# A change to a kernel

A Trainium2 kernel in Tile. Each change is traced through the code before it is run; then its result is given, and at the end why.

## The inputs

From the reference program:

~~~python
D_MODEL = 1024
BATCH = 1
SEQ = 512
DEPTH = 2
CHUNK = 64
Q_BLOCK = 128
N_MIXERS = 2
MEM_LEN = 256
MEM_WIDTH = D_MODEL // 4
MEM_HEADS = 4
MEM_HEAD_DIM = MEM_WIDTH // MEM_HEADS
TOKEN_WIDTH = D_MODEL - MEM_WIDTH
MIX_WIDTH = TOKEN_WIDTH + MEM_WIDTH
DIFF_HEAD_DIM = 64
DIFF_HEADS = TOKEN_WIDTH // (2 * DIFF_HEAD_DIM)
DIFF_PROJ = 3 * TOKEN_WIDTH + MEM_WIDTH
GLA_HEADS = 4
GLA_V_DIM = TOKEN_WIDTH // GLA_HEADS
GLA_K_DIM = GLA_V_DIM // 2
GLA_GATE_RANK = 16
GLA_GATE_TAU = 16.0
GLA_PROJ = 2 * GLA_HEADS * GLA_K_DIM + 2 * TOKEN_WIDTH + GLA_GATE_RANK + MEM_WIDTH
REL_BUCKETS = 32
REL_MAX_DIST = 128
D_FF = ((8 * D_MODEL // 3 + 127) // 128) * 128
CONV_WIDTH = 3
EPS = 1e-6
N_DIFF_LAYERS = (DEPTH + N_MIXERS - 1) // N_MIXERS
N_GLA_LAYERS = DEPTH // N_MIXERS
kernel_name = 'hybrid_diffattn_gla_memxattn_convffn'
_drawn_inputs = setup_inputs
def setup_inputs(seed: int = 0) -> dict:
    key = jax.random.key(seed)
    ks = jax.random.split(key, 21)
    f32 = jnp.float32
    def nrm(k, shape, scale):
        return jax.random.normal(k, shape, f32) * scale
    def gain(k, shape):
        return 1.0 + 0.05 * jax.random.normal(k, shape, f32)
    return {
        'x': nrm(ks[0], (BATCH, SEQ, D_MODEL), 1.0),
        'mem': nrm(ks[1], (BATCH, MEM_LEN, D_MODEL), 1.0),
        'rel_bias': nrm(ks[2], (REL_BUCKETS, DIFF_HEADS), 0.5),
        'attn_norm': gain(ks[3], (DEPTH, D_MODEL)),
        'ffn_norm': gain(ks[4], (DEPTH, D_MODEL)),
        'mem_norm': gain(ks[5], (DEPTH, D_MODEL)),
        'w_in_diff': nrm(ks[6], (N_DIFF_LAYERS, D_MODEL, DIFF_PROJ), D_MODEL ** -0.5),
        'diff_qk_norm': gain(ks[7], (N_DIFF_LAYERS, 2, DIFF_HEAD_DIM)),
        'diff_lambda': nrm(ks[8], (N_DIFF_LAYERS, 4, DIFF_HEAD_DIM), 0.1),
        'diff_out_norm': gain(ks[9], (N_DIFF_LAYERS, 2 * DIFF_HEAD_DIM)),
        'w_in_gla': nrm(ks[10], (N_GLA_LAYERS, D_MODEL, GLA_PROJ), D_MODEL ** -0.5),
        'gla_gate_w': nrm(ks[11], (N_GLA_LAYERS, GLA_GATE_RANK, GLA_HEADS * GLA_K_DIM), GLA_GATE_RANK ** -0.5),
        'gla_gate_b': nrm(ks[12], (N_GLA_LAYERS, GLA_HEADS * GLA_K_DIM), 0.1),
        'gla_out_norm': gain(ks[13], (N_GLA_LAYERS, GLA_V_DIM)),
        'w_mem_kv': nrm(ks[14], (DEPTH, D_MODEL, 2 * MEM_WIDTH), D_MODEL ** -0.5),
        'mem_qk_norm': gain(ks[15], (DEPTH, 2, MEM_HEAD_DIM)),
        'w_out': nrm(ks[16], (DEPTH, MIX_WIDTH, D_MODEL), MIX_WIDTH ** -0.5),
        'w_up': nrm(ks[17], (DEPTH, D_MODEL, 2 * D_FF), D_MODEL ** -0.5),
        'conv_w': nrm(ks[18], (DEPTH, CONV_WIDTH, 2 * D_FF), CONV_WIDTH ** -0.5),
        'conv_b': nrm(ks[19], (DEPTH, 2 * D_FF), 0.02),
        'w_down': nrm(ks[20], (DEPTH, D_FF, D_MODEL), D_FF ** -0.5),
    }
def setup_inputs(seed=0):
    import zlib
    import numpy as np
    out = dict(_drawn_inputs(seed))
    spreads = {}
    factors = {'mem_norm': 8.0,
     'gla_gate_b': 3.493,
     'gla_out_norm': 12.316,
     'mem_qk_norm': 8.0,
     'conv_b': 2.956}
    for name, (base, spread) in spreads.items():
        noise = np.random.default_rng([zlib.crc32(name.encode()), seed]).standard_normal(out[name].shape)
        drawn = base * np.exp(spread * noise) if base else spread * noise
        out[name] = __import__('jax').numpy.asarray(drawn.astype(out[name].dtype))
    for name, factor in factors.items():
        out[name] = (out[name] * factor).astype(out[name].dtype)
    return out
~~~

## The kernel

This version passes the check below. Parts that the changes do not touch are left out, as marked.

~~~python
import math
from bisect import bisect
from collections import deque
from contextlib import ExitStack
from itertools import cycle
import concourse.bass as bass
import concourse.tile as tile
from concourse import mybir
from concourse._compat import with_exitstack
F32 = mybir.dt.float32
F32R = mybir.dt.float32r
I32 = mybir.dt.int32
AF = mybir.ActivationFunctionType
ALU = mybir.AluOpType
AX = mybir.AxisListType
PSUM = bass.MemoryType.PSUM
DRAM = bass.MemoryType.DRAM
D = 1024
S = 512
KT = D // 128
NB = S // 128
MEM = 256
DFF = 2816
NJ = 2 * DFF // 128
EPS = 1e-6
LAM_INIT = 0.8 - 0.6 * math.exp(-0.3 * 0)
WTILE = 1024
HALVES = (6, 5)
XS = 36
WB = 6
STEPS, FILL = (8, 16), (4.65, 1.95, 1.8)
TOGETHER = (((0, 2), (0, 0)), ((0, 3),), ((0, 1), (1, 1)), ((1, 2), (1, 0)), ((1, 3),))
NT = 3 * len(TOGETHER)
PREPARE, FINISH = {4: 2, 6: 3, 9: 4, 11: 5}, {6: 0, 8: 1, 11: 2, 13: 3, 16: 4}
MLOGITS, MVALUES = {2: 0, 3: 1, 5: 2, 6: 3}, {5: 0, 8: 1}
K8 = tuple(range(KT))
C4 = tuple(range(4))
PASS = ([[(c, (0, 1, 6, 7, 2)) for c in C4], [(c, (3, 4, 5)) for c in C4]],
        [[(c, (0, 1, 2, 6, 7)) for c in (0, 1, 2)] + [(3, (0, 1, 2))],
         [(c, (3, 4, 5)) for c in (0, 1, 2)] + [(3, (6, 7, 3, 4, 5))]])
def _pieces():
    plan = []
    def piece(key, name, i, ks, *ranges):
        plan.append((key, name, i, ks, ranges))
    for l in range(2):
        if l == 0:
            w = "w_in_diff"
            piece(("qk", 0), w, 0, K8, (0, 256), (768, 1024))
            piece(("vm", 0), w, 0, K8, (1536, 1792), (2304, 2560))
            piece(("kv", 0), "w_mem_kv", 0, K8, (0, 512))
            piece(("qk", 1), w, 0, K8, (256, 512), (1024, 1280))
            piece(("v", 1), w, 0, K8, (1792, 2304))
            piece(("qk", 2), w, 0, K8, (512, 768), (1280, 1536))
            piece(("kv", 1), "w_mem_kv", 1, K8, (0, 512))
        else:
            w = "w_in_gla"
            piece(("gm", 1), w, 0, K8, (2304, 2576))
            for c in range(5):
                piece(("g", c), w, 0, K8, (512 * c, min(512 * c + 512, 2304)))
        for i, part in enumerate(PASS[l]):
            for c, ks in part:
                piece(("o", l, i, c), "w_out", l, ks, (256 * c, 256 * c + 256))
        base = 0
        for nq in HALVES:
            for q in range(base, base + nq):
                piece(("ua", l, q), "w_up", l, K8, (256 * q, 256 * q + 256))
                piece(("ug", l, q), "w_up", l, K8, (DFF + 256 * q, DFF + 256 * q + 256))
            for c in range(4):
                piece(("dn", l, base, c), "w_down", l, tuple(range(2 * base, 2 * base + 2 * nq)),
                      (256 * c, 256 * c + 256))
            base += nq
    return plan
def _blocks():
    out = []
    for key, name, i, ks, ranges in _pieces():
        w = sum(b - a for a, b in ranges)
        step = WTILE // w
        out.append([(name, i, ks[j:j + step], ranges, w) for j in range(0, len(ks), step)])
    return out
class Filler:
    def __init__(self):
        self.q = deque()
        self.credit = 0.0
    def add(self, cost, fn):
        self.q.append((cost, fn))
    def mark(self, name):
        self.q.append((0.0, name))
    def _pop(self):
        cost, fn = self.q.popleft()
        if isinstance(fn, str):
            return fn
        fn()
        self.credit -= cost
        return None
    def fill(self, us):
        self.credit = min(self.credit, 0.0) + us
        while self.q and (self.credit > 0 or isinstance(self.q[0][1], str)):
            self._pop()
    def need(self, name):
        if any(fn == name for _, fn in self.q):
            credit = self.credit
            while self._pop() != name:
                pass
            self.credit = credit
    def flush(self):
        while self.q:
            self._pop()
        self.credit = 0.0
@with_exitstack
def trunk(ctx, tc, head_d, x_t, mem_t, wpack, cols_a_d, cols_d, conv_d, gate_d, rel_bias, diff_lambda, consts, onehot, out):
    nc = tc.nc
    mm = nc.tensor.matmul
    V, A, G = nc.vector, nc.scalar, nc.gpsimd
    perm = ctx.enter_context(tc.tile_pool(name="perm", bufs=1))
    xs = ctx.enter_context(tc.tile_pool(name="xs", bufs=1))
    wp = ctx.enter_context(tc.tile_pool(name="wp", bufs=2))
    cp = ctx.enter_context(tc.tile_pool(name="cp", bufs=4))
    ps = ctx.enter_context(tc.tile_pool(name="ps", bufs=2, space=PSUM))
    dr = ctx.enter_context(tc.tile_pool(name="dr", bufs=1, space=DRAM))
    ctx.enter_context(tc.manual_schedule(engines={mybir.EngineType.PE}))
    def bank(tag):
        return ps.tile([128, 512], F32, name=f"ps_{tag}", tag=tag)
    def xtile():
        return xs.tile([128, S], F32, name="xt", tag="xs", bufs=XS)
    def split_tiles(pool=None, tag="xs", bufs=XS):
        pool = pool or xs
        return (pool.tile([128, S], F32R, name=tag + "h", tag=tag, bufs=bufs),
                pool.tile([128, S], F32R, name=tag + "l", tag=tag, bufs=bufs))
    def small(name, bufs=None):
        return cp.tile([128, 16], F32, name=name, tag=name, bufs=bufs)
    def blk(b, w=128):
        return slice(w * b, w * b + w)
    C = perm.tile([128, 512], F32, name="C")
    ident = C[:, 0:128]
    MP, MF = C[:, 128:256].bitcast(I32), C[:, 256:384].bitcast(I32)
    ones = C[:, 384:512]
    eps = perm.tile([128, 1], F32, name="eps")
    V.memset(eps, EPS)
    def transpose(dst, src):
        n = src.shape[0]
        nc.tensor.transpose(dst, src, ident[:n, :n])
    fed = {}
    def in_turn(ins, *behind):
        key = "A" if ins.ins.engine == mybir.EngineType.Activation else "V"
        if fed:
            for prev in (fed.get(key),) + behind:
                if prev is not None:
                    tc.add_manual_dep(ins.ins, prev.ins.name, mybir.DependencyInfo(
                        mybir.DependencyClass.NoSync, mybir.DependencyReason.DATA), reason="in turn")
            fed[key] = ins
        return ins
    def tables(name):
        tc.keep_in_program_order(A.preload_act_table_set(name))
    def newton(v, y, t):
        in_turn(V.tensor_mul(t, y, y))
        V.scalar_tensor_tensor(t, t, -0.5, v, op0=ALU.mult, op1=ALU.mult)
        V.scalar_tensor_tensor(y, t, 1.5, y, op0=ALU.add, op1=ALU.mult)
# ... lines 158 to 174 left out
    at = [0]
    def split_weights(c, raw, hi, lo, pin=()):
        ins = A.copy(hi[:, c], raw[:, c]), V.tensor_sub(lo[:, c], raw[:, c], hi[:, c].bitcast(F32))
        if fed:
            in_turn(ins[0], fed.get("exp"))
            in_turn(ins[1], fed.get("sum"))
        else:
            for i in pin:
                tc.keep_in_program_order(ins[i])
    def raw_tile():
        return wp.tile([128, WTILE], F32, name="raw", tag="raw", bufs=3)
    def load_raw(raw, n):
        nc.sync.dma_start(raw[:, :n], wpack[at[0], :, :n])
        at[0] += 1
        return raw
# ... lines 190 to 192 left out
    def ahead():
        while len(raw_q) < 3 and done[0] + len(raw_q) < len(order):
            _, n, w = order[done[0] + len(raw_q)]
            raw_q.append(load_raw(raw_tile(), n * w))
    def make_block(raws=None, pin=()):
# ... lines 198 to 206 left out
        hi, lo = (wp.tile([128, WTILE], F32R, name=t, tag=t, bufs=WB) for t in ("whi", "wlo"))
# ... lines 208 to 211 left out
    used = [0]
    def weights(key, by_block=False):
        i = used[0]
        assert plan[i][0] == key, (plan[i][0], key)
        limit = first_of[i] + WB if by_block else first_of[min(i + 2, len(plan))]
        while done[0] < min(max(limit, first_of[i + 1]), len(order)):
            make_block()
        used[0] += 1
        parts, made[i] = made[i], None
        return parts
    def freed(i, k):
        if k in [sum(len(b[2]) for b in blocks[i][:j + 1]) - 1 for j in range(len(blocks[i]))] and done[0] < len(order):
            make_block(pin=(0, 1))
    def split(hi, lo, src, gain, turn=False):
        ins = (A.activation(hi, src, AF.Copy, scale=gain),
               V.scalar_tensor_tensor(lo, src, gain, hi.bitcast(F32), op0=ALU.mult, op1=ALU.subtract))
        if turn:
            in_turn(ins[0])
            in_turn(ins[1])
    F = Filler()
    def gemm(sh, sl, nb, key, w, evac, hook=None):
        got, open_ = [], {}
        piece = [q[0] for q in plan].index(key)
        def unit(b, k0, k1):
            if not got:
                got.extend(weights(key, True))
            if k0 == 0:
                open_[b] = bank("mm")[:, :w]
            p = open_[b]
            for k in range(k0, k1):
                hi, lo = got[k]
                mm(p, sh[k][:, blk(b)], hi, start=k == 0, stop=False)
                mm(p, sh[k][:, blk(b)], lo, start=False, stop=False)
                mm(p, sl[k][:, blk(b)], hi, start=False, stop=k == KT - 1)
                if b == nb - 1:
                    freed(piece, k)
            if k1 == KT:
                if hook is not None and b == 0:
                    hook()
                evac(b, open_.pop(b))
        for b in range(nb):
            for k in range(0, KT, 2):
                F.add(6 * w / 2370.0, lambda b=b, k=k: unit(b, k, k + 2))
    def product(p, parts, n, pairs, ids=None):
        ids = range(len(parts)) if ids is None else ids
        first, last = (ids[0], ids[-1]) if len(ids) == len(parts) else (0, len(parts) - 1)
        for i in ids:
            (hi, lo), (bh, bl) = parts[i], pairs[i]
            mm(p, hi[:, blk(n)], bh, start=i == first, stop=False)
            mm(p, hi[:, blk(n)], bl, start=False, stop=False)
            mm(p, lo[:, blk(n)], bh, start=False, stop=i == last)
    xT = [None] * KT
    xh, xl = [None] * KT, [None] * KT
    xres = dr.tile([KT, 128, S], F32, name="xres")
    bias_d = dr.tile([6, 640], F32, name="bias_d")
    cols_a = perm.tile([128, 32], F32, name="cols_a")
    cols = perm.tile([128, 26], F32, name="cols")
    cv = [perm.tile([128, 4, NJ], F32, name=f"cv{l}") for l in range(2)]
    nlam = perm.tile([128, 1], F32, name="nlam")
    kmT = [None, perm.tile([128, 2, MEM], F32, name="kmT1")]
    vm = [None, perm.tile([128, 2, MEM], F32, name="vm1")]
    r_x = perm.tile([128, 3, 4], F32, name="r_x")
    r_mem = perm.tile([128, 2], F32, name="r_mem")
    def col(i, t=cols):
        return t[:, i:i + 1]
# ... lines 277 to 284 left out
    def group_norm(pool, y, nb, ng, d, on_dve=False):
        ss = small("ss")
        for b in range(0, nb, 2):
            sq = xtile()[:, :2 * ng * d]
            A.activation(sq, y[:, b:b + 2].rearrange("p b n -> p (b n)"), AF.Square)
            V.reduce_sum(ss[:, b * ng:(b + 2) * ng], sq.rearrange("p (g d) -> p g d", d=d), axis=AX.X)
        r = rsqrt(ss[:, :nb * ng], nb * ng, 1.0 / d, on_dve)
        yv = y.rearrange("p b (g d) -> p (b g) d", d=d)
        V.tensor_mul(yv, yv, r.unsqueeze(2).to_broadcast([128, nb * ng, d]))
    def bias_rows(rb, oh, bs):
        for c in (slice(0, 512), slice(512, 640)):
            n = c.stop - c.start
            p = bank("lg")
            mm(p[:6, :n], rb, oh[:, c], start=True, stop=True)
            V.tensor_copy(bs[c.start // 512], p[:6, :n])
    def lam(lv, lp):
        l2 = small("l2", 1)[:, :2]
        lv4 = lv.rearrange("p (a c b) -> p a c b", a=2, c=2)
        V.tensor_mul(lp, lv4[:, :, 0], lv4[:, :, 1])
        V.reduce_sum(l2, lp, axis=AX.X)
        A.activation(l2, l2, AF.Exp)
        V.scalar_tensor_tensor(nlam, l2[:, 1:2], -LAM_INIT, l2[:, 0:1], op0=ALU.add, op1=ALU.subtract)
    tables("natural_log_exp_and_others")
    memT = [xtile() for _ in range(4)]
    first = [bank("mm"), bank("mm"), bank("sm"), bank("sm")]
    def squares(src, acc):
        sq = xtile()
        A.activation(sq, src, AF.Square)
        if acc[0] is not None:
            V.tensor_add(sq, sq, acc[0])
        acc[0] = sq
    def token_rsqrt(tag, sq, nb, y, on_dve=False):
        p = bank(tag)
        for b in range(nb):
            mm(p[:, b:b + 1], sq[:, blk(b)], ones[:, 0:1], start=True, stop=True)
        return rsqrt(p[:, :nb], nb, 1.0 / D, on_dve, y=y)
    def small_vectors():
        for c in (c_dq, c_mq(0), c_mq(1)):
            V.tensor_scalar_mul(c, c, 0.125)
        V.tensor_scalar_mul(c_do, c_do, 1.0 - LAM_INIT)
        for t in range(3):
            V.tensor_scalar_mul(c_go(t), c_go(t), 0.5)
        lam(lv, xtile()[:, 0:128].rearrange("p (a b) -> p a b", a=2))
    E = mybir.EngineType
    load = nc.sync.dma_start
    with tc.tile_pool(name="ini", bufs=1) as ip, tc.manual_schedule(engines={E.Activation, E.DVE, E.Pool, E.SP}):
        idle = ip.tile([128, 512], F32, name="idle")
        rb = ip.tile([32, 6], F32, name="rb")
        oh = ip.tile([32, 640], F32, name="oh")
# ... lines 334 to 339 left out
        raws = [ip.tile([128, WTILE], F32, name=f"raw{i}") for i in range(4)]
        for t in (blk(0, S // 2), blk(1, S // 2)):
            A.dma_start(raws[0][:, t], wpack[0, :, t])
        head = ip.tile([128, 32 + S], F32, name="head")
# ... lines 344 to 351 left out
        at[0] = 4
# ... lines 353 to 358 left out
        parts, acc, split_w = [], [None], [None]
        made.append(parts)
        done[0] = 4
        def operands(k):
            if k % 2 == 0:
                split_w[0] = [wp.tile([128, WTILE], F32R, name=n, tag=n, bufs=WB) for n in ("whi", "wlo")]
            c = blk(k % 2, S)
            hi, lo = split_w[0]
            xh[k], xl[k] = split_tiles()
            if k == 0:
                for t in (blk(0, S // 2), blk(1, S // 2)):
                    V.tensor_copy(hi[:, t], raws[0][:, t])
                V.tensor_sub(lo[:, c], raws[0][:, c], hi[:, c].bitcast(F32))
                for t in (blk(0, S // 2), blk(1, S // 2)):
                    split(xh[0][:, t], xl[0][:, t], xT[0][:, t], col(0, head))
            else:
                split(xh[k], xl[k], xT[k], col(k, head))
                split_weights(c, raws[k // 2], hi, lo)
            parts.append((hi[:, c], lo[:, c]))
            squares(xT[k], acc)
        operands(0)
        for k in range(KT):
# ... lines 381 to 386 left out
            if k == KT - 2:
                for j in range(4):
                    if j == 3:
                        token_rsqrt("lg", acc[0], NB, r_x[:, 0])
                    make_block(second)
                weights(("qk", 0), True)
                small_vectors()
                for c in range(2):
                    load(bias_d[:, 512 * c:min(512 * c + 512, 640)], bs[c])
            hi, lo = parts[k]
            terms = (xh[k], hi), (xh[k], lo), (xl[k], hi)
            full, left, right = slice(0, S), blk(0, S // 2), blk(1, S // 2)
            todo = [(b, i, full) for b in range(NB) for i in range(3)]
            if k == 0:
                todo = [(0, 0, left), (1, 0, left), (0, 0, right), (1, 0, right)] + sorted(
                    [u for u in todo if u[:2] not in ((0, 0), (1, 0))], key=lambda u: u[1])
            for b, i, t in todo:
                xp, w = terms[i]
                mm(first[b][:, t], xp[:, blk(b)], w[:, t], start=k == 0 and i == 0 and t is not right,
                   stop=k == KT - 1 and i == 2)
    load(C[:, 0:384], consts[:, 0:384])
    for i in range(4):
        load(memT[i], mem_t[i])
    for l in range(2):
        load(cv[l].rearrange("p a b -> p (a b)"), conv_d[l])
    mem_acc = [None]
    def mem_squares():
        for i in range(4):
            squares(memT[i], mem_acc)
        sq = mem_acc[0]
        V.tensor_add(sq[:, 0:256], sq[:, 0:256], sq[:, 256:512])
    def mem_kv(l):
        hs, ls = [None] * KT, [None] * KT
        km = [None]
        def operands(ks=range(KT)):
            if l == 0:
                mem_squares()
            if km[0] is None:
                km[0] = xtile().rearrange("p (b n) -> p b n", b=2)
            for k in ks:
                if k % 2 == 0:
                    mh, ml = split_tiles()
                c = blk(k % 2, 256)
                hs[k], ls[k] = mh[:, c], ml[:, c]
                split(hs[k], ls[k], memT[k // 2][:, c], c_mem(l, k))
        def ev(b, p):
            in_turn(A.activation(km[0][:, b], p[:, :256], AF.Copy, scale=r_mem[:, b:b + 1]))
            in_turn(A.activation(vm[l][:, b], p[:, 256:], AF.Copy, scale=r_mem[:, b:b + 1]))
        def keys(tag="lg"):
            F.need(f"kv{l}")
            p = bank(tag)
            for hp in range(2):
                for b in range(2):
                    transpose(p[:, 256 * hp + 128 * b:256 * hp + 128 * b + 128], km[0][:, b, blk(hp)])
            in_turn(A.activation(kmT[l].rearrange("p a b -> p (a b)"), p, AF.Copy, scale=c_mk(l)))
        gemm(hs, ls, 2, ("kv", l), 512, ev,
             (lambda: token_rsqrt("lg", mem_acc[0], 2, r_mem)) if l == 0 else None)
        F.add(0.0, lambda: group_norm(None, km[0], 2, 4, 64))
        F.mark(f"kv{l}")
        return operands, keys
    class MemAttn:
        def __init__(self, pool, l, qm, mix, on_dve):
            self.pool, self.l, self.qm, self.mix, self.on_dve = pool, l, qm, mix, on_dve
            self.live = {}
        def norm(self):
            group_norm(self.pool, self.qm, NB, 4, 64, self.on_dve)
        def queries(self):
            self.qT = [xtile() for _ in range(2)]
            for hp in range(2):
                p = bank("tp")
                for b in range(NB):
                    transpose(p[:, blk(b)], self.qm[:, b, blk(hp)])
                in_turn(A.activation(self.qT[hp], p, AF.Copy, scale=c_mq(self.l)))
        def logits(self, *blocks):
            banks = [(bank(tag), bank(tag)) for _, tag in zip(blocks, ("lg", "sm"))]
            for b, pl in zip(blocks, banks):
                for hp in range(2):
                    for j in range(2):
                        hh = blk(j, 64)
                        mm(pl[j][:, blk(hp, 256)], self.qT[hp][hh, blk(b)], kmT[self.l][hh, hp], start=True, stop=True)
            for b, pl in zip(blocks, banks):
                self.softmax(b, pl)
        def softmax(self, b, pl):
            sm, rc = small("smm")[:, :4], small("rcm")[:, :4]
            for j in range(2):
                nm = small("nmm")
                in_turn(V.tensor_reduce(nm[:, :2], pl[j].rearrange("p (a b) -> p a b", a=2), axis=AX.X, op=ALU.max,
                                        negate=True))
                pe = xtile()
                for hp in range(2):
                    A.activation(pe[:, blk(hp, 256)], pl[j][:, blk(hp, 256)], AF.Exp, bias=nm[:, hp:hp + 1],
                                 accum_out=sm[:, 2 * j + hp:2 * j + hp + 1])
                V.reciprocal(rc[:, blk(j, 2)], sm[:, blk(j, 2)])
                pv = pe.rearrange("p (a b) -> p a b", a=2)
                V.tensor_mul(pv, pv, rc[:, blk(j, 2)].unsqueeze(2).to_broadcast([128, 2, 256]))
                self.live[2 * b + j] = pe
        def turn(self, u):
            pe = self.live[u]
            pt = bank("tp")
            for t in range(4):
                transpose(pt[:, blk(t)], pe[:, blk(t)])
            pT = xtile()
            in_turn((V.tensor_copy if self.l or u % 2 == 0 else A.copy)(pT, pt))
            self.live[u] = pT
        def values(self, pair):
            if pair == 0:
                for hp in range(2):
                    self.mix[6 + hp] = split_tiles() if self.l else split_tiles(self.pool, "mx", 4)
            po = bank("sm")
            for b in range(2):
                pT = [self.live.pop(2 * (2 * pair + b) + j) for j in range(2)]
                for hp in range(2):
                    for kb in range(2):
                        for j in range(2):
                            mm(po[blk(j, 64), blk(2 * hp + b)], vm[self.l][:, kb, blk(2 * hp + j, 64)],
                               pT[j][:, blk(2 * hp + kb)], start=kb == 0, stop=kb == 1)
            for hp in range(2):
                mh, ml = self.mix[6 + hp]
                split(mh[:, blk(pair, 256)], ml[:, blk(pair, 256)], po[:, blk(hp, 256)], 1.0, True)
    def diff_layer(pool, mix, acc):
        r = r_x[:, 0]
        qm = pool.tile([128, NB, MEM], F32, name="qm", bufs=1)
        kmT[0] = pool.tile([128, 2, MEM], F32, name="kmT0", bufs=1)
        vm[0] = pool.tile([128, 2, MEM], F32, name="vm0", bufs=1)
        v0 = pool.tile([128, NB, 256], F32, name="v0", bufs=1)
        v12 = pool.tile([128, NB, 512], F32, name="v12", bufs=1)
        vs = [v0, v12[:, :, 0:256], v12[:, :, 256:512]]
        qk = {}
        def halves(d0, d1):
            def ev(b, p):
                in_turn(A.activation(d0[:, b], p[:, :256], AF.Copy, scale=r[:, b:b + 1]))
                in_turn(A.activation(d1[:, b], p[:, 256:], AF.Copy, scale=r[:, b:b + 1]))
            return ev
        def project_qk(pr):
            qk[pr] = (pool.tile([128, NB, 256], F32, name="qs", bufs=1),
                      pool.tile([128, NB, 256], F32, name="ks", bufs=1))
            gemm(xh, xl, NB, ("qk", pr), 512, halves(*qk[pr]))
            F.mark(f"qk{pr}")
        heads, pairs, scales = {}, {}, []
        def norms(pr, i):
            F.need(f"qk{pr}")
            group_norm(pool, qk[pr][i], NB, 4, 64)
        def prepare(h):
            pr, j = divmod(h, 2)
            t2 = []
            for src, g, nm in zip(qk[pr], (c_dq, c_dk), ("qT", "kT")):
                dst = pool.tile([128, S], F32, name=nm, bufs=3)
                p = bank("tp")
                for b in range(NB):
                    transpose(p[:, blk(b)], src[:, b, blk(j)])
                in_turn(A.activation(dst, p, AF.Copy, scale=g))
                t2.append(dst)
            if j == 0:
                pairs[pr] = dict(s2=small("smd").rearrange("p (m b) -> p m b", b=8), nm=small("nmd"), rc=small("rcd"))
            heads[h] = dict(q=t2[0], k=t2[1], v=vs[pr], j=j, left=NB)
        live = {}
        def members(t):
            pr, s = divmod(t, len(TOGETHER))
            out, at = [], 0
            for j, i in TOGETHER[s]:
                out.append((2 * pr + j, i, 4 * j + i, at))
                at += 128 * (i + 1)
            return pr, out, at
        def bias(h):
            bt = heads[h]["bt"] = pool.tile([128, S], F32, name="bt", bufs=2)
            src = bass.AP(tensor=bias_d.tensor, offset=bias_d[h].offset + 1, ap=[[1, 128], [1, 512]])
            nc.sync.dma_start(bt, src)
            G.memset(bt[0:64, 0:64], -1e30)
        def logits(t):
            pr, group, _ = members(t)
            P = pairs[pr]
            s2, nm, rc = P["s2"], P["nm"], P["rc"]
            for h, _, _, _ in group:
                if "bt" not in heads[h]:
                    bias(h)
            pls = bank("lg"), bank("lg")
            for h, i, _, at in group:
                nk = 128 * (i + 1)
                cuts = (0, nk) if i == 0 else (0, nk // 2, nk)
                for k0, k1 in zip(cuts, cuts[1:]):
                    for m in range(2):
                        hh = blk(m, 64)
                        mm(pls[m][:, at + k0:at + k1], heads[h]["q"][hh, blk(i)], heads[h]["k"][hh, k0:k1],
                           start=True, stop=True)
            e = xtile(), xtile()
            for m in range(2):
                for h, i, g, at in group:
                    c = slice(at, at + 128 * (i + 1))
                    n1 = nm[:, 8 * m + g:8 * m + g + 1]
                    in_turn(V.tensor_tensor_reduce(
                        out=e[m][:, c], in0=pls[m][:, c], in1=heads[h]["bt"][:, 127 + 128 * i::-1], scale=-1.0,
                        scalar=1e38, op0=ALU.add, op1=ALU.min, accum_out=n1))
                    fed["exp"] = A.activation(e[m][:, c], e[m][:, c], AF.Exp, scale=-1.0, bias=n1,
                                              accum_out=s2[:, m, g:g + 1])
            ids = sorted(g for _, _, g, _ in group)
            step = max(ids[-1] - ids[0], 1)
            b, lr = slice(ids[0], ids[-1] + 1, step), slice(8 + ids[0], 9 + ids[-1], step)
            V.reciprocal(rc[:, b], s2[:, 1, b])
            V.scalar_tensor_tensor(rc[:, lr], rc[:, b], nlam, s2[:, 0, b], op0=ALU.mult, op1=ALU.mult)
            for _, i, g, at in group:
                c = slice(at, at + 128 * (i + 1))
                fed["sum"] = V.scalar_tensor_tensor(e[1][:, c], e[1][:, c], rc[:, 8 + g:9 + g], e[0][:, c],
                                                    op0=ALU.mult, op1=ALU.add)
            live[t] = e[1]
        def turn(t):
            _, _, n = members(t)
            pt = bank("tp")
            for c in range(0, n, 128):
                transpose(pt[:, c:c + 128], live[t][:, c:c + 128])
            wT = xtile()
            in_turn(A.copy(wT[:, :n], pt[:, :n]))
            live[t] = wT
        def values(t):
            pr, group, _ = members(t)
            wT = live.pop(t)
            for h, i, _, at in group:
                H = heads[h]
                if "po" not in H:
                    F.need(f"v{pr}")
                    H["po"] = bank("sm")
                for kb in range(i + 1):
                    mm(H["po"][:, blk(i)], wT[:, at + 128 * kb:at + 128 * kb + 128], H["v"][:, kb, blk(H["j"])],
                       start=kb == 0, stop=kb == i)
                H["left"] -= 1
                if H["left"] == 0:
                    output(h, pairs[pr]["s2"][:, 0, 4 * H["j"]:4 * H["j"] + NB])
        def output(h, s0):
            po = heads[h]["po"]
            rs, ss, sq = small("rs0")[:, :NB], small("ss")[:, :NB], xtile()
            V.reciprocal(rs, s0)
            for b in range(NB):
                in_turn(A.activation(sq[:, blk(b)], po[:, blk(b)], AF.Square, scale=rs[:, b:b + 1],
                                     accum_out=ss[:, b:b + 1]))
            y, close = rsqrt(ss, NB, 1.0 / 128, later=True)
            def scale():
                close()
                V.tensor_mul(rs, rs, y)
                o = heads[h]["o"] = pool.tile([128, NB, 128], F32, name="o", bufs=2)
                in_turn(V.tensor_mul(o, po.rearrange("p (b d) -> p b d", d=128),
                                     rs.unsqueeze(2).to_broadcast([128, NB, 128])))
            scales.append(scale)
        def finish(h):
            p = bank("tp")
            for b in range(NB):
                transpose(p[:, blk(b)], heads[h]["o"][:, b])
            mh, ml = split_tiles()
            split(mh, ml, p, c_do, True)
            mix[h] = (mh, ml)
        qk[0] = (pool.tile([128, NB, 256], F32, name="qs", bufs=1),
                 pool.tile([128, NB, 256], F32, name="ks", bufs=1))
        ev = halves(*qk[0])
        for b in range(NB):
            ev(b, first[b])
        norms(0, 0)
        norms(0, 1)
        gemm(xh, xl, NB, ("vm", 0), 512, halves(v0, qm))
        F.mark("v0")
        ops0, keys0 = mem_kv(0)
        F.fill(12.0)
        prepare(0)
        F.fill(2.5)
        prepare(1)
        ops0()
        F.fill(5.0)
        ma = MemAttn(pool, 0, qm, mix, False)
        fed["on"] = None
        for t in range(NT + 3):
            if t == 0:
                project_qk(1)
                gemm(xh, xl, NB, ("v", 1), 512, lambda b, p: in_turn(A.activation(
                    v12[:, b], p, AF.Copy, scale=r[:, b:b + 1])))
                F.mark("v1")
                project_qk(2)
            if t == 4:
                ops1, keys1 = mem_kv(1)
            if 4 <= t < 8:
                ops1((2 * t - 8, 2 * t - 7))
            if t == 2:
                keys0("tp")
            if t == 14:
                keys1("tp")
            if t == 10:
                load_x(x_t)
                out_proj(0, mix, 0, None)
            if t == 16:
                rest = out_proj(0, mix, 1, acc, 5)
            f = FILL[bisect(STEPS, t)]
            new = t == 5
            if t in PREPARE and t > 4:
                prepare(PREPARE[t])
            if t < NT and not new:
                logits(t)
            if t in FINISH:
                finish(FINISH[t])
            if 0 <= t - 2 < NT:
                values(t - 2)
            if t < NT and new:
                logits(t)
            F.fill(f)
            if 0 <= t - 1 < NT:
                turn(t - 1)
            while scales:
                scales.pop()()
            if t - 1 in MLOGITS:
                ma.turn(2 * MLOGITS[t - 1])
            if t in MVALUES:
                ma.values(MVALUES[t])
            if t in MLOGITS:
                ma.logits(MLOGITS[t])
            if t == NT + 2:
                F.flush()
            if t == 0:
                F.need("v0")
                ma.norm()
            F.fill(f / 2)
            if t == 4:
                prepare(PREPARE[t])
            if t in (3, 7):
                norms((t + 1) // 4, 0)
                norms((t + 1) // 4, 1)
            F.fill(f / 2)
            if t - 1 in MLOGITS:
                ma.turn(2 * MLOGITS[t - 1] + 1)
            if t == 1:
                ma.queries()
            if t == NT + 2:
                finish(5)
        fed.clear()
        rest()
        F.flush()
    def gla_layer(pool, mix, acc):
        r = r_x[:, 2]
        qm = pool.tile([128, NB, MEM], F32, name="qm", bufs=1)
        q = pool.tile([128, NB, 384], F32, name="q", bufs=1)
        k = pool.tile([128, NB, 384], F32, name="k", bufs=1)
        v = pool.tile([128, NB, 768], F32, name="gv", bufs=1)
        rr = pool.tile([128, NB, 768], F32, name="rr", bufs=1)
        gl = pool.tile([128, NB, 16], F32, name="gl", bufs=1)
        gl3, gw3 = split_tiles()
        gl3, gw3 = gl3[:96], gw3[:96, :384]
        rq, rh = small("rq", 2), small("rh", 1)
        def scales():
            token_rsqrt("sm", acc[0], NB, r_x[:, 2], True)
            V.tensor_scalar_mul(rq[:, :NB], r, 96.0 ** -0.5)
            V.tensor_scalar_mul(rh[:, :NB], r, 0.5)
        def copy(dst, src, b, sc=r):
            A.activation(dst, src, AF.Copy, scale=sc[:, b:b + 1])
        def ev_gl(b, p):
            copy(gl[:, b], p[:, :16], b)
            copy(qm[:, b], p[:, 16:], b)
        def ev_r(b, p, off, w):
            th = xtile()[:, :w]
            d = rr[:, b, off:off + w]
            A.activation(th, p, AF.Tanh, scale=rh[:, b:b + 1])
            copy(d, p, b)
            V.scalar_tensor_tensor(d, th, 1.0, d, op0=ALU.add, op1=ALU.mult)
        def ev0(b, p):
            copy(q[:, b], p[:, :384], b, rq)
            copy(k[:, b, :128], p[:, 384:], b)
        def ev1(b, p):
            copy(k[:, b, 128:], p[:, :256], b)
            copy(v[:, b, :256], p[:, 256:], b)
        gemm(xh, xl, NB, ("gm", 1), 272, ev_gl, scales)
        F.flush()
        gemm(xh, xl, NB, ("g", 0), 512, ev0)
        gemm(xh, xl, NB, ("g", 1), 512, ev1)
        F.mark("qk")
        gemm(xh, xl, NB, ("g", 2), 512, lambda b, p: copy(v[:, b, 256:], p, b))
        F.mark("v")
        gemm(xh, xl, NB, ("g", 3), 512, lambda b, p: ev_r(b, p, 0, 512))
        F.mark("r0")
        gemm(xh, xl, NB, ("g", 4), 256, lambda b, p: ev_r(b, p, 512, 256))
        F.mark("r1")
        ma = MemAttn(pool, 1, qm, mix, True)
        G.memset(gl3.bitcast(F32), 1.0)
        G.memset(gl3[32:64].bitcast(F32), 0.0)
# ... lines 763 to 767 left out
        V.tensor_sub(gw3[64:96], gw[64:96], gw3[64:96].bitcast(F32))
        F.fill(1.0)
        p = bank("tp")
        for b in range(NB):
            transpose(p[:16, blk(b)], gl[:, b])
# ... lines 773 to 781 left out
        for h in range(4):
# ... lines 783 to 789 left out
            sums.append(pool.tile([96, S], F32, name=f"gs{h}", bufs=1))
# ... lines 791 to 826 left out
        def products(h):
# ... lines 828 to 834 left out
            x = qx[h] = pool.tile([96, NB, 192], F32, name="qx", bufs=2)
# ... lines 836 to 842 left out
        def scores(h):
            pp = bank("lg")
            for b in range(NB):
                mm(pp[:, blk(b)], ke[:, blk(b)], qi[:, blk(b)], start=True, stop=True)
            V.copy_predicated(sv, MF.unsqueeze(1).to_broadcast([128, NB, 128]),
                              pp.rearrange("p (b n) -> p b n", b=NB))
        def past_scores(h, b2):
            pp = bank("lg")
            for b in (2 * b2, 2 * b2 + 1):
                mm(pp[:, blk(b % 2, 192)], ki[:, blk(b)], qx[h][:, b], start=True, stop=True)
            pv = pp[:, :384].rearrange("p (b c n) -> p b c n", b=2, c=3)
            V.copy_predicated(
                sv[:, 2 * b2:2 * b2 + 2].rearrange("p b (c n) -> p b c n", c=2),
                MP.rearrange("p (c n) -> p c n", c=2).unsqueeze(1).to_broadcast([128, 2, 2, 64]), pv[:, :, 0:3:2])
            A.copy(sv[0:64, 2 * b2:2 * b2 + 2, 64:128], pv[0:64, :, 1])
        def turn_keys(h):
            pt = bank("tp")
            for b in range(3):
                transpose(pt[:, blk(b, 96)], ed[:, blk(b)])
            kd[h] = pool.tile([128, 3, 96], F32, name="kd", bufs=1)
            A.copy(kd[h].rearrange("p b d -> p (b d)"), pt[:, :288])
        state = {}
        def states(h, b2):
# ... lines 866 to 871 left out
            for b in bs:
                sl = p[:96, blk(b % 2, 192)]
                sn = pool.tile([96, 192], F32, name="st", bufs=4)
# ... lines 875 to 879 left out
        def outputs(h, b2):
            hv = blk(h, 192)
            if b2 == 0:
                o_[h] = pool.tile([128, NB, 192], F32, name="go", bufs=2)
            po = bank("sm")
            for b in (2 * b2, 2 * b2 + 1):
                oc = blk(b % 2, 192)
                mm(po[:, oc], s[:, blk(b)], v[:, b, hv], start=True, stop=b == 0)
                if b:
                    mm(po[:, oc], qx[h][:, b, 0:128], state[b - 1], start=False, stop=True)
            A.copy(o_[h][:, 2 * b2:2 * b2 + 2].rearrange("p b d -> p (b d)"), po[:, :384])
        def gate(pair):
            F.need(f"r{pair}")
            for h in (2 * pair, 2 * pair + 1):
                V.tensor_mul(rr[:, :, blk(h, 192)], rr[:, :, blk(h, 192)], o_[h])
        def finish(pair):
            for t in range(3 * pair, 3 * pair + 3):
                p = bank("tp")
                for b in range(NB):
                    transpose(p[:, blk(b)], rr[:, b, blk(t)])
                mh, ml = split_tiles()
                split(mh, ml, p, c_go(t % 3))
                mix[t] = (mh, ml)
                F.fill(1.2)
        decays(0)
        F.need("qk")
        F.fill(2.5)
        products(0)
        F.fill(2.5)
        f = 3.6
        for h in range(4):
            scores(h)
            past_scores(h, 0)
            F.fill(f)
            past_scores(h, 1)
            turn_keys(h)
            if h < 3:
                decays(h + 1)
            F.fill(f)
            states(h, 0)
            states(h, 1)
            if h < 3:
                products(h + 1)
            F.fill(f)
            if h == 2:
                gate(0)
            outputs(h, 0)
            outputs(h, 1)
            group_norm(pool, o_[h], NB, 1, 192, True)
            F.fill(f)
            if h == 2:
                finish(0)
                load_x(xres)
                out_proj(1, mix, 0, None)
        gate(1)
        F.fill(5.6)
        finish(1)
        F.flush()
    def load_x(src):
        for k in range(KT):
            xT[k] = xtile()
            nc.sync.dma_start(xT[k], src[k])
    def update(n, p, gain, acc):
        in_turn(V.tensor_add(xT[n], xT[n], p))
        if gain is None:
            return
        xh[n], xl[n] = split_tiles()
        split(xh[n], xl[n], xT[n], gain(n))
        squares(xT[n], acc)
    def out_proj(l, mix, part, acc, late=None):
        got, kk = {}, dict(PASS[l][part])
        turns = cycle(("mm", "mm", "sm", "sm") if late is not None else ("mm", "sm") if acc else ("mm",))
        def unit(n, i):
            c, ks = n // 2, kk[n // 2]
            if i == 0:
                if c not in got:
                    got[c] = weights(("o", l, part, c))
                got["p", n] = bank(next(turns))
            p = got["p", n]
            product(p, got[c], n % 2, [mix[k] for k in ks], (i,))
            if i == len(ks) - 1:
                update(n, p, None if acc is None else (lambda k: c_ffn(l, k)), acc)
        def give(units):
            for u in units:
                F.add(0.65, lambda u=u: unit(*u))
        units = [(2 * c + n, i) for c, ks in PASS[l][part] for n in range(2) for i in range(len(ks))]
        if (l, part) == (0, 0):
            units[:10] = sorted(units[:10], key=lambda u: u[1] // 2)
        if late is None:
            return give(units)
        early = [u for u in units if u[0] < 4 and kk[u[0] // 2][u[1]] != late]
        give([u for u in early if u[0] < 3])
        return lambda: give([u for u in early if u[0] == 3] + [u for u in units if u not in early])
    def ffn(pool, l, acc):
        rB = pool.tile([128, S], F32, name="rB", bufs=1)
        us = [pool.tile([128, S + 128], F32, name=f"u{i}", bufs=1)[:, :S + 2] for i in range(4)]
        for u in us:
            G.memset(u[:, 0:2], 0.0)
        nu = [0]
        def up(parts, n):
            i = nu[0]
            nu[0] += 1
            p = bank("mm" if i % 4 < 2 else "sm")
            product(p, parts, n, list(zip(xh, xl)))
            return p, us[i % 4]
        def conv(p, u, j):
            V.tensor_mul(u[:, 2:], p, rB)
            c = pool.tile([128, S], F32, name="cvo", bufs=6)
            A.activation(c, u[:, 2:], AF.Identity, scale=cv[l][:, 2, j:j + 1], bias=cv[l][:, 3, j:j + 1])
            V.scalar_tensor_tensor(c, u[:, 1:S + 1], cv[l][:, 1, j:j + 1], c, op0=ALU.mult, op1=ALU.add)
            V.scalar_tensor_tensor(c, u[:, 0:S], cv[l][:, 0, j:j + 1], c, op0=ALU.mult, op1=ALU.add)
            return c
        def row_scales(sq):
            p = bank("tp")
            mm(p, ones, sq, start=True, stop=True)
            v, t = xtile(), xtile()
            A.activation(rB, p, AF.Ln, scale=1.0 / D, bias=eps)
            V.tensor_scalar(v, p, 1.0 / D, EPS, op0=ALU.mult, op1=ALU.add)
            A.activation(rB, rB, AF.Exp, scale=-0.5)
            newton(v, rB, t)
        base = 0
        for half, nq in enumerate(HALVES):
            mids = []
            for q in range(base, base + nq):
                wa = weights(("ua", l, q))
                wg = None
                for n in range(2):
                    ua = up(wa, n)
                    wg = wg or weights(("ug", l, q))
                    if q == 0 and n == 0:
                        row_scales(acc[0])
                    ug = up(wg, n)
                    ca = conv(*ua, 2 * q + n)
                    cg = conv(*ug, 22 + 2 * q + n)
                    A.activation(cg, cg, AF.Silu)
                    V.tensor_mul(ca, ca, cg)
                    mh, ml = split_tiles() if len(mids) < 5 else split_tiles(pool, "mid", 18)
                    A.copy(mh, ca)
                    V.tensor_sub(ml, ca, mh.bitcast(F32))
                    mids.append((mh, ml))
            last = half == 1
            if last and l == 0:
                tables("natural_log_exp_and_others")
            acc2 = [None]
            for c in range(4):
                pn = bank("lg"), bank("tp")
                parts = weights(("dn", l, base, c))
                for n in range(2):
                    product(pn[n], parts, n, mids)
                for n in range(2):
                    if last and l == 1 and c == 3 and n == 1:
                        for t, queue in ((blk(0, S // 2), nc.sync), (blk(1, S // 2), nc.scalar)):
                            V.tensor_add(xT[7][:, t], xT[7][:, t], pn[n][:, t])
# ... lines 1033 to 1041 left out
    acc = None
    for l in range(2):
        with tc.tile_pool(name=f"at{l}", bufs=2) as pool:
# ... lines 1045 to 1052 left out
        with tc.tile_pool(name=f"ff{l}", bufs=2) as pool:
# ... lines 1054 to 1057 left out
    same = (i[:, None] // 64) == (i[None, :] // 64)
# ... lines 1059 to 1070 left out
def kernel(**inputs):
# ... lines 1072 to 1079 left out
    def wide(a, n):
        return a.reshape(n, 128).T
    blocks = [b for piece in _blocks() for b in piece]
    wpack = np.zeros((len(blocks), 128, WTILE), np.float32)
    for i, (name, l, ks, ranges, w) in enumerate(blocks):
# ... lines 1085 to 1107 left out
    for name, a in layouts.items():
        a = np.ascontiguousarray(a)
        arrays[f"in_{name}_dram"] = a
        args.append(nc.dram_tensor(f"in_{name}_dram", a.shape, mybir.dt.from_np(a.dtype),
                                   kind="ExternalInput").ap())
    args.append(nc.dram_tensor("out_0_dram", (KT, 128, S), F32, kind="ExternalOutput").ap())
# ... lines 1114 to 1118 left out
~~~

## The check

Each version is built for the chip and then run in the instruction-level simulator with its race detector on. The run must end, and the outputs must be finite and agree with the reference within bounds. A version can fail by a data race, a semaphore race, a deadlock, NaN or inf, wrong values, a read of memory that it has not written, or a refusal by the build. The simulator fills memory that was never written with NaN and refuses most reads of bytes that still belong to an earlier tile. Tile gives a tile its slot at its first write; tiles of one tag take their slots in the order in which the code first writes them, while other ready work may be reordered; a deadlock over slots is found when the kernel is built.

## Change 1, to the kernel above

~~~diff
--- before.py
+++ after.py
@@ -28,14 +28,14 @@
 HALVES = (6, 5)
 XS = 36
 WB = 6
-STEPS, FILL = (8, 16), (4.65, 1.95, 1.8)
+STEPS, FILL = (8, 11, 16), (3.25, 3.4, 2.1, 2.2)
 TOGETHER = (((0, 2), (0, 0)), ((0, 3),), ((0, 1), (1, 1)), ((1, 2), (1, 0)), ((1, 3),))
 NT = 3 * len(TOGETHER)
-PREPARE, FINISH = {4: 2, 6: 3, 9: 4, 11: 5}, {6: 0, 8: 1, 11: 2, 13: 3, 16: 4}
-MLOGITS, MVALUES = {2: 0, 3: 1, 5: 2, 6: 3}, {5: 0, 8: 1}
+PREPARE, FINISH = {4: 2, 5: 3, 9: 4, 11: 5}, {6: 0, 8: 1, 11: 2, 13: 3, 16: 4}
+MLOGITS, MVALUES = {13: 0, 14: 1, 15: 2, 16: 3}, {16: 0}
 K8 = tuple(range(KT))
 C4 = tuple(range(4))
-PASS = ([[(c, (0, 1, 6, 7, 2)) for c in C4], [(c, (3, 4, 5)) for c in C4]],
+PASS = ([[(c, (0, 1, 2)) for c in C4], [(c, (3, 4, 6, 7, 5)) for c in C4]],
         [[(c, (0, 1, 2, 6, 7)) for c in (0, 1, 2)] + [(3, (0, 1, 2))],
          [(c, (3, 4, 5)) for c in (0, 1, 2)] + [(3, (6, 7, 3, 4, 5))]])
 def _pieces():
@@ -46,11 +46,11 @@
         if l == 0:
             w = "w_in_diff"
             piece(("qk", 0), w, 0, K8, (0, 256), (768, 1024))
-            piece(("vm", 0), w, 0, K8, (1536, 1792), (2304, 2560))
+            piece(("v", 0), w, 0, K8, (1536, 2048))
+            piece(("qk", 1), w, 0, K8, (256, 512), (1024, 1280))
             piece(("kv", 0), "w_mem_kv", 0, K8, (0, 512))
-            piece(("qk", 1), w, 0, K8, (256, 512), (1024, 1280))
-            piece(("v", 1), w, 0, K8, (1792, 2304))
             piece(("qk", 2), w, 0, K8, (512, 768), (1280, 1536))
+            piece(("vm", 2), w, 0, K8, (2048, 2560))
             piece(("kv", 1), "w_mem_kv", 1, K8, (0, 512))
         else:
             w = "w_in_gla"
@@ -419,9 +419,9 @@
         hs, ls = [None] * KT, [None] * KT
         km = [None]
         def operands(ks=range(KT)):
-            if l == 0:
-                mem_squares()
             if km[0] is None:
+                if l == 0:
+                    mem_squares()
                 km[0] = xtile().rearrange("p (b n) -> p b n", b=2)
             for k in ks:
                 if k % 2 == 0:
@@ -508,9 +508,9 @@
         qm = pool.tile([128, NB, MEM], F32, name="qm", bufs=1)
         kmT[0] = pool.tile([128, 2, MEM], F32, name="kmT0", bufs=1)
         vm[0] = pool.tile([128, 2, MEM], F32, name="vm0", bufs=1)
-        v0 = pool.tile([128, NB, 256], F32, name="v0", bufs=1)
-        v12 = pool.tile([128, NB, 512], F32, name="v12", bufs=1)
-        vs = [v0, v12[:, :, 0:256], v12[:, :, 256:512]]
+        v01 = pool.tile([128, NB, 512], F32, name="v01", bufs=1)
+        v2 = pool.tile([128, NB, 256], F32, name="v2", bufs=1)
+        vs = [v01[:, :, 0:256], v01[:, :, 256:512], v2]
         qk = {}
         def halves(d0, d1):
             def ev(b, p):
@@ -602,7 +602,7 @@
             for h, i, _, at in group:
                 H = heads[h]
                 if "po" not in H:
-                    F.need(f"v{pr}")
+                    F.need(f"v{pr // 2 * 2}")
                     H["po"] = bank("sm")
                 for kb in range(i + 1):
                     mm(H["po"][:, blk(i)], wT[:, at + 128 * kb:at + 128 * kb + 128], H["v"][:, kb, blk(H["j"])],
@@ -639,41 +639,39 @@
             ev(b, first[b])
         norms(0, 0)
         norms(0, 1)
-        gemm(xh, xl, NB, ("vm", 0), 512, halves(v0, qm))
+        gemm(xh, xl, NB, ("v", 0), 512, lambda b, p: A.activation(v01[:, b], p, AF.Copy, scale=r[:, b:b + 1]))
         F.mark("v0")
-        ops0, keys0 = mem_kv(0)
         F.fill(12.0)
         prepare(0)
         F.fill(2.5)
         prepare(1)
-        ops0()
-        F.fill(5.0)
+        F.flush()
         ma = MemAttn(pool, 0, qm, mix, False)
         fed["on"] = None
         for t in range(NT + 3):
             if t == 0:
                 project_qk(1)
-                gemm(xh, xl, NB, ("v", 1), 512, lambda b, p: in_turn(A.activation(
-                    v12[:, b], p, AF.Copy, scale=r[:, b:b + 1])))
-                F.mark("v1")
+                ops0, keys0 = mem_kv(0)
                 project_qk(2)
-            if t == 4:
+                gemm(xh, xl, NB, ("vm", 2), 512, halves(v2, qm))
+                F.mark("v2")
                 ops1, keys1 = mem_kv(1)
-            if 4 <= t < 8:
-                ops1((2 * t - 8, 2 * t - 7))
-            if t == 2:
+            if t < 4:
+                ops0((2 * t, 2 * t + 1))
+            if 8 <= t < 12:
+                ops1((2 * t - 16, 2 * t - 15))
+            if t == 12:
                 keys0("tp")
-            if t == 14:
-                keys1("tp")
-            if t == 10:
+            if t == 12:
                 load_x(x_t)
                 out_proj(0, mix, 0, None)
             if t == 16:
+                keys1("tp")
                 rest = out_proj(0, mix, 1, acc, 5)
             f = FILL[bisect(STEPS, t)]
             new = t == 5
-            if t in PREPARE and t > 4:
-                prepare(PREPARE[t])
+            if t == 11:
+                prepare(5)
             if t < NT and not new:
                 logits(t)
             if t in FINISH:
@@ -694,20 +692,23 @@
             if t in MLOGITS:
                 ma.logits(MLOGITS[t])
             if t == NT + 2:
-                F.flush()
-            if t == 0:
-                F.need("v0")
+                ma.turn(7)
+            if t == 11:
+                F.need("v2")
                 ma.norm()
             F.fill(f / 2)
-            if t == 4:
+            if t in (4, 5, 9):
                 prepare(PREPARE[t])
-            if t in (3, 7):
-                norms((t + 1) // 4, 0)
-                norms((t + 1) // 4, 1)
+            if t in (3, 8):
+                norms((t + 2) // 5, 0)
+                norms((t + 2) // 5, 1)
             F.fill(f / 2)
-            if t - 1 in MLOGITS:
+            if t == NT + 2:
+                ma.values(1)
+                F.flush()
+            elif t - 1 in MLOGITS:
                 ma.turn(2 * MLOGITS[t - 1] + 1)
-            if t == 1:
+            if t == 12:
                 ma.queries()
             if t == NT + 2:
                 finish(5)
@@ -948,7 +949,7 @@
         squares(xT[n], acc)
     def out_proj(l, mix, part, acc, late=None):
         got, kk = {}, dict(PASS[l][part])
-        turns = cycle(("mm", "mm", "sm", "sm") if late is not None else ("mm", "sm") if acc else ("mm",))
+        turns = cycle(("mm", "mm", "lg", "lg") if l == 0 and late is not None else ("mm", "mm", "sm", "sm") if late is not None else ("mm", "sm") if acc else ("mm",))
         def unit(n, i):
             c, ks = n // 2, kk[n // 2]
             if i == 0:
@@ -963,11 +964,11 @@
             for u in units:
                 F.add(0.65, lambda u=u: unit(*u))
         units = [(2 * c + n, i) for c, ks in PASS[l][part] for n in range(2) for i in range(len(ks))]
-        if (l, part) == (0, 0):
-            units[:10] = sorted(units[:10], key=lambda u: u[1] // 2)
         if late is None:
             return give(units)
         early = [u for u in units if u[0] < 4 and kk[u[0] // 2][u[1]] != late]
+        if l == 0:
+            early.sort(key=lambda u: u[1] > 1)
         give([u for u in early if u[0] < 3])
         return lambda: give([u for u in early if u[0] == 3] + [u for u in units if u not in early])
     def ffn(pool, l, acc):
~~~

### Trace

1. The diff, in order.
 - `STEPS, FILL`: filler time per trip becomes 3.25 for t<8, 3.4 for t=8..10, 2.1 for 11..15, 2.2 from 16.
 - `PREPARE`, `MLOGITS`, `MVALUES`: head 3 is prepared at t=5; memory logits run at 13..16, values(0) at 16.
 - `PASS`: pass 0 takes operands 0,1,2; pass 1 takes 3,4,6,7,5.
 - `_pieces`: order becomes qk0, v0 (512 wide), qk1, kv0, qk2, vm2, kv1.
 - `operands`: `mem_squares` only once, on the first call.
 - `v01`, `v2` replace `v0`, `v12`; `need` names become v0 and v2.
 - Before the loop, `F.flush()` replaces the last fill; kv0 moves into the loop.
 - Loop: queue order, `ops0`, `ops1`, `keys0`, `keys1`, `load_x`, `prepare`, `norms`, the memory turns and values(1) move.
 - `out_proj`: layer 0 late pass cycles tags mm, mm, lg, lg; `early` is sorted.

2. Weight order. `weights` asserts `plan[i][0] == key`. Consumption follows the filler queue: v0, then `project_qk(1)`, `mem_kv(0)`, `project_qk(2)`, `("vm", 2)`, `mem_kv(1)`, then the output pieces. That equals the new `_pieces` order, so the assertion holds.

3. Value columns. Piece v0 covers 1536..2048, which is pairs 0 and 1; vm2 covers 2048..2560, pair 2 then the memory query. `vs = [v01[:, :, 0:256], v01[:, :, 256:512], v2]` and `halves(v2, qm)` match. `need(f"v{pr // 2 * 2}")` gives v0, v0, v2. Closed.

4. Filler arithmetic. A 512-wide unit costs 6*512/2370 = 1.2962. qk1 has 16 units, kv0 has 8 (nb=2), qk2 16, vm2 16, kv1 8. The preceding `F.flush()` sets `self.credit = 0.0`. Each trip t<8 gives f + f/2 + f/2 = 6.5, and `fill` carries negative credit forward, so a unit is popped when the cumulative time exceeds the cost of all units before it. Boundaries: qk1 ends at 20.74, kv0 at 31.11, qk2 at 51.85, vm2 at 72.59, kv1 at 82.96.

5. Are memory operands there when kv0 starts? Cumulative time is 19.5 after t=2, below 20.74. At t=3 `ops0((6, 7))` is issued before the fills, so all `hs[k]` exist. `mem_squares` ran at t=0, before the hook reads `mem_acc[0]`. For kv1, time is 72.4 after t=10, below 72.59; t=11 issues `ops1((6, 7))` first. Both close.

6. `norms(1)` at t=3 follows fills reaching 24.4, beyond 20.74. `norms(2)` at t=8 follows 52 or more, beyond 51.85. Neither forces an early pop.

7. `qs` and `ks` have `bufs=1`, so the qk2 projection reuses the slot of qk1. Is its first write after the last read of pair 1? The last readers are the transposes of `prepare(3)`, now placed at t=5 by `if t in (4, 5, 9)`, which stands after `F.fill(f)` and one `F.fill(f / 2)`.
 - After t=4 the cumulative time is 32.5. `F.fill(f)` at t=5 brings 35.75.
 - qk2 units are popped at thresholds 31.11, 32.41, 33.70 and 35.00. 35.75 exceeds 35.00, so the fourth unit (b=0, k=6..7) is issued here and calls `evac`.
 - That evacuation writes `d0[:, 0]` (new `qs`) and then `d1[:, 0]` (new `ks`), both through `in_turn` on ScalarE.
 The new tiles therefore request their only slots before `prepare(3)` has been issued.

8. Can the evacuation merely wait while TensorE advances? TensorE is in program order by `manual_schedule(engines={mybir.EngineType.PE})`. What follows at t=5:
 - `turn(4)`: `pt = bank("tp")`, four-block transposes, then `in_turn(A.copy(wT[:, :n], pt[:, :n]))`. `in_turn` orders this copy behind `fed["A"]`, which is the `ks` evacuation.
 - `F.fill(f / 2)` brings 37.375, beyond 36.29: qk2 b=1 starts in the second `mm` bank. The first holds b=0. This alone does not block.
 - `prepare(3)`: the q transposes take the other `tp` bank and can run; they read old `qs`. Their ScalarE copy is also behind the `ks` evacuation.
 - The k transposes need a third `tp` bank. The pool has `bufs=2`, so they wait for the copy of `turn(4)` to free its bank.

9. The cycle. With the q transposes finished, old `qs` is free and the `qs` evacuation can go. The `ks` evacuation waits for old `ks` to be released, that is for the k transposes of `prepare(3)`. Those wait for a `tp` bank. The banks are held until the `turn(4)` copy or the q copy runs, and both are kept behind the `ks` evacuation by `tc.add_manual_dep`. No member can move.

10. Could ScalarE take the copy first? `if fed:` is true, since `fed["on"] = None` is set before the loop, and `halves` uses `in_turn` on both writes, so the order is fixed. In the kernel before the change, a 512-wide v1 projection stood between qk1 and qk2 and `prepare(3)` stood at the head of t=6; the change shortens the gap to kv0's 10.37.

11. `TensorE` side of the remaining hunks, briefly. At t=16 and 17 the late pass may open an `lg` bank before memory logits of block 3 want two, and units with operands 6 and 7 must not be issued before `values(1)`. kv1 has 8 units to 82.96, and cumulative time is 76.6 after t=11 and 93.4 after t=15. Pass 0 needs 24*0.65 = 15.6 more, to 98.56. At t=16 the first fill reaches 95.6, still in pass 0, so logits(3) precedes any late unit. By the fills of t=17 before `values(1)` the time is 102.2, or 3.64 into the late pass, which is six units with i of 0 or 1 (the sixth starts at 3.25, the seventh at 3.9). Operand 6 is not touched. That closes, narrowly.

12. Slots of `xs` at t=11: the 16 of `xh`/`xl` are past their last use at t=10 (vm2's last unit starts at 71.29, below 72.4). ops1 holds 8, km 2, mix up to 6, weights of attention about 5, well under 36.

13. Ranking. The cycle of steps 7 to 9 follows from program order, tag order and fixed ScalarE order, on every schedule, and lies at t=5. Nothing earlier was found. The forecast is that the build finds a slot deadlock between the `ks` evacuation and the `tp` banks.

Verdict before the run: it deadlocks (chance of passing: 5 in 100).

### Result

The version deadlocked.

~~~text
DeadlockException: Deadlock detected!
Tile bt_1624 (needed by I-1625, InstDMACopy from kernel.py::553) is waiting for a slot of tag 'bt' (without tag= or offset=, a tile's tag is its name) of pool 'at0' (bufs=2); all of that tag's slots are held by bt_1133, bt_1302.
Tile raw_1345 (needed by I-1346, InstDMACopy from kernel.py::187) is waiting for a slot of tag 'raw' (without tag= or offset=, a tile's tag is its name) of pool 'wp' (bufs=3); all of that tag's slots are held by raw_1044, raw_1056, raw_1081.
Tile ps_tp_1194 (needed by I-1195, InstMatmult from kernel.py::141) is waiting for a slot of tag 'tp' of pool 'ps' (bufs=2); all of that tag's slots are held by ps_tp_1172, ps_tp_1187.
Tile ks_626 (needed by I-1171, InstActivation from kernel.py::518) is waiting for a slot of tag 'ks' (without tag= or offset=, a tile's tag is its name) of pool 'at0' (bufs=1); all of that tag's slots are held by ks_624.
If the tiles on a line above must be live at the same time, raise bufs= for their tag or give some of them another tag.
  line 1115, in kernel: with _tile.TileContext(nc) as tc:
~~~

## Trying a fix

Steps 7 to 9 found this fault. In the message, `ks_626`, the `ks` of pair 2, waits for `ks_624`, that of pair 1, while `ps_tp_1194`, the bank for the k transposes of `prepare(3)`, waits for `ps_tp_1172` and `ps_tp_1187`. The `bt` and `raw` lines are likely followers.

~~~diff
--- before.py
+++ after.py
@@ -671,6 +671,6 @@
             f = FILL[bisect(STEPS, t)]
             new = t == 5
-            if t == 11:
-                prepare(5)
+            if t in (5, 11):
+                prepare(PREPARE[t])
             if t < NT and not new:
                 logits(t)
@@ -698,5 +698,5 @@
                 ma.norm()
             F.fill(f / 2)
-            if t in (4, 5, 9):
+            if t in (4, 9):
                 prepare(PREPARE[t])
             if t in (3, 8):
~~~

At the head of t=5 the cumulative time is 32.5, so only two qk2 units are issued; the evacuating one needs more than 35.00. Both transposes of `prepare(3)` then precede it. Head 0 left its `qT` and `kT` slots after t=2, so `bufs=3` holds. By count `xs` stays below 36 in the tight trips t=3, 10 and 13. The late `wp` blocks reach exactly six, and left-out lines could hide a second fault; a pass is likely. Chance of passing: 82 in 100.

The patched version passed the check.

The run confirms the order fix for the check; the patched version was not run on a chip. The patch cures the fault: the last reads of pair 1 are now issued before the new writes. It drops no work: at t=5 `prepare(3)` now stands ahead of `values(3)`, `logits(5)`, `turn(4)` and the filler that it used to follow. The two hunks move one call and were tested together. The pass shows no slot deadlock, but it does not measure the forecast's `xs` and `wp` counts. No second place shows the slip on these two tags: the last reads of pair 0, in `prepare(1)`, stand before the loop, and pair 2 has no successor for `qs` and `ks`.

## Why change 1 failed

The deciding rule comes from the code: a tag with `bufs=1` takes its next tile only after the last read of the old one, and here that read needs a bank which the ordered ScalarE queue frees only after the next tile's write. The order of first writes in tag `tp`, which puts that bank behind the two held ones, closes the circle.

In the original kernel the filler time at the head of t=6 stood at 75.3, against 76.48 for the same qk2 unit, because v1 lay between qk1 and qk2.

On a chip. The build stops while the instructions are being ordered, so no program exists and nothing reaches a chip.

The trace in hindsight. The forecast was right, and by the real cause. Steps 7 to 9 decided it and hold. The message's lack of a `qs` line agrees with step 9, where the `qs` evacuation can go. One line of step 1 is false as worded: 3.25, 3.4, 2.1 and 2.2 are values of `f`, and a trip gives twice that, as step 4 reckons. The recount confirms 1.2962, 20.74, 31.11, 72.59, 98.56 and the six late units of step 11. Step 10 gave the old protection without its sum. Step 12's "about 5" was an estimate. The patched version keeps the code of steps 11 and 12, and its pass shows no failure there, though it does not measure their counts.

To carry over. When filler work or a call is moved around a tag whose slots are all in use (here `bufs=1`), add up the filler time to find whether the first write of the next tile is issued before the last read of the tile whose slot it needs, and whether an ordered engine then holds back the banks which that read needs.
